# A change to a kernel

A Trainium2 kernel in raw Bass. Each change is traced through the code before it is run; then its result is given, and at the end why.

## The inputs

From the reference program:

~~~python
D_MODEL = 1024
BATCH = 1
SEQ = 1024
DEPTH = 2
ML_HEADS = 4
ML_DK = 64
ML_DV = 128
ML_CHUNK = 64
CONV_K = 4
GLA_HEADS = 4
GLA_DK = 64
GLA_DV = 128
GLA_CHUNK = 64
GLA_LOWRANK = 16
GLA_TAU = 16.0
ML_QK_W = ML_HEADS * ML_DK
ML_V_W = ML_HEADS * ML_DV
GLA_QK_W = GLA_HEADS * GLA_DK
GLA_V_W = GLA_HEADS * GLA_DV
AB_SPLITS = (2 * ML_QK_W, ML_V_W, ML_V_W, ML_HEADS, ML_HEADS, GLA_QK_W, GLA_QK_W, GLA_V_W, GLA_V_W, GLA_LOWRANK)
AB_IN = sum(AB_SPLITS)
AB_OUT = ML_V_W + GLA_V_W
SWA_Q_HEADS = 16
SWA_KV_HEADS = 2
SWA_HEAD_DIM = 64
SWA_GROUP = SWA_Q_HEADS // SWA_KV_HEADS
WINDOW = 128
ROT_DIM = SWA_HEAD_DIM // 4
ROPE_THETA = 500000.0
QKV_W = (SWA_Q_HEADS + 2 * SWA_KV_HEADS) * SWA_HEAD_DIM
N_GROUPS = 4
EXPERTS_PER_GROUP = 8
N_EXPERTS = N_GROUPS * EXPERTS_PER_GROUP
TOP_K = 2
D_FF_EXPERT = 512
MOE_BLOCK = 128
EPS = 1e-6
kernel_name = "hybrid_mlstm_gla_swa_hmoe"
F32 = jnp.float32
~~~

The reference program's inputs, by name, type and shape:

~~~text
x: float32 [1, 1024, 1024]
positions: int32 [1, 1024]
mix_norm: float32 [2, 1024]
ffn_norm: float32 [2, 1024]
final_norm: float32 [1024]
ab_w_in: float32 [1, 1024, 3096]
ab_conv_w: float32 [1, 4, 512]
ab_conv_b: float32 [1, 512]
ml_igate_b: float32 [1, 4]
ml_fgate_b: float32 [1, 4]
ml_head_norm: float32 [1, 512]
gla_w_lr_up: float32 [1, 16, 256]
gla_gate_b: float32 [1, 256]
gla_head_norm: float32 [1, 512]
ab_w_out: float32 [1, 1024, 1024]
swa_w_qkv: float32 [1, 1024, 1280]
swa_b_qkv: float32 [1, 1280]
swa_sinks: float32 [1, 16]
swa_w_o: float32 [1, 1024, 1024]
swa_b_o: float32 [1, 1024]
router_group_w: float32 [2, 1024, 4]
router_group_b: float32 [2, 4]
router_expert_w: float32 [2, 1024, 32]
router_expert_b: float32 [2, 32]
expert_w_gate: float32 [2, 32, 1024, 512]
expert_w_up: float32 [2, 32, 1024, 512]
expert_w_down: float32 [2, 32, 512, 1024]
~~~

## The kernel

This version passes the check below. Parts that the changes do not touch are left out, as marked.

~~~python
from contextlib import ExitStack
import concourse.bass as bass
from concourse import mybir
F32 = mybir.dt.float32
F32R = mybir.dt.float32r
I32 = mybir.dt.int32
U32 = mybir.dt.uint32
ALU = mybir.AluOpType
ACT = mybir.ActivationFunctionType
AX = mybir.AxisListType
ds = bass.ds
P = 128
BANK = 512
# ... lines 14 to 20 left out
Q_HEADS, KV_HEADS, HEAD_DIM, WINDOW = 16, 2, 64, 128
ROT = HEAD_DIM // 4
# ... lines 23 to 25 left out
def bc(ap, axis, n):
    a = ap.unsqueeze(axis)
    shape = list(a.shape)
    shape[axis] = n
    return a.broadcast_to(shape)
class Memory:
    def __init__(self, nc, ctx, prefix, keeper=None):
        self.nc, self.ctx, self.prefix, self.sems = nc, ctx, prefix, []
        if keeper is None:
            ctx.callback(self.clear)
        else:
            self.sems = keeper.sems
    def clear(self):
        if self.sems:
            self.nc.clear_and_free_semaphores(self.sems)
            self.nc.all_engine_barrier()
    def sb(self, name, shape, dtype=F32):
        return self.ctx.enter_context(self.nc.sbuf_tensor(f"{self.prefix}_{name}", shape, dtype))
    def ps(self, name, shape, dtype=F32):
        return self.ctx.enter_context(self.nc.psum_tensor(f"{self.prefix}_{name}", shape, dtype))
    def sem(self, name):
        self.sems.append(self.nc.alloc_semaphore(f"{self.prefix}_{name}"))
        return self.sems[-1]
# ... lines 49 to 66 left out
        self.block_hot, self.work = exact[:, 256:768].rearrange("p (k l n) -> p k l n", k=2, l=LEVELS), x[:, 256:320].rearrange("p (k n) -> p k n", k=2)
        self.none, self.table = x[:, 0:256], x[:, 256:512]
        self.both, self.before = (exact[:, at:at + 128].rearrange("p (t e) -> p t e", t=4) for at in (768, 896))
# ... lines 70 to 102 left out
        last = v.tensor_scalar(R.before[:, 0], R.hot[:, 0, 0], 0.0, None, ALU.mult)
    else:
        last = v.tensor_tensor(R.before[:, t % 4], R.before[:, (t - 1) % 4].bitcast(F32), R.both[:, (t - 1) % 4].bitcast(F32), ALU.add)
# ... lines 106 to 127 left out
        last = v.tensor_scalar(R.slot_hot[:, k], c["iota"][:], R.slot[:, k:k + 1], None, ALU.is_equal)
# ... lines 129 to 134 left out
        last = mm(entered, R.slot_hot[:, k], R.block_hot[:, k].rearrange("p l n -> p (l n)"), start=(k == 0), stop=(k == 1))
# ... lines 136 to 157 left out
def split_tensor(mem, name, shape):
# ... lines 159 to 174 left out
def experts(nc, keeper, c, A, layer, R, logits, weight, u_rows, y_rows, raw, raw_ready, over, after, ahead):
    E, UNITS, RAW, SPLIT = N_EXPERTS, 12, len(raw), 4
# ... lines 177 to 180 left out
    with ExitStack() as ctx:
        mem = Memory(nc, ctx, f"exp{layer}", keeper)
        two = lambda name, shape, dt=F32: [mem.sb(f"{name}{j}", shape, dt) for j in range(2)]
        split = [split_tensor(mem, f"w{s}", [P, 2048]) for s in range(SPLIT)]
# ... lines 185 to 192 left out
        (last_hi, last_lo), hot = split_tensor(mem, "last", [P, 1024]), mem.sb("hot", [P, 8, P], F32R)
# ... lines 194 to 275 left out
        def tensor(pe):
# ... lines 277 to 283 left out
            def multiply(unit, x_parts, k0, K, outs, first, last_unit):
# ... lines 285 to 287 left out
                hi, lo = x_parts
# ... lines 289 to 352 left out
        def scalar(act):
# ... lines 354 to 375 left out
            for half, (turned, done) in enumerate(((first_turned, first_hi), (x_turned_s, x_hi_s))):
                act.wait_ge(turned, 1)
                nc.scalar.activation(x_hi[:, 4 * half:4 * half + 4], x_turned[:, 4 * half:4 * half + 4], ACT.Copy).then_inc(done, 1)
# ... lines 379 to 408 left out
            for cols in row_halves:
                nc.scalar.activation(last_hi[:, cols], y_out[:, cols], ACT.Copy, scale=w_slot[:] if weighted else 1.0).then_inc(last_hi_made, 1)
# ... lines 411 to 413 left out
        def vector(dve):
# ... lines 415 to 417 left out
            def make_lo(unit):
                dve.wait_ge(hi_ready, number(unit) + 1)
                hi, lo = split[split_slot(unit)]
                nc.vector.tensor_tensor(lo[:], raw[raw_slot(unit)][:], hi[:].bitcast(F32), ALU.subtract).then_inc(lo_ready[split_slot(unit)], 1)
            def x_low(e):
                dve.wait_ge(x_hi_s, e + 1)
                nc.vector.tensor_tensor(x_lo[:], x_turned[:], x_hi[:].bitcast(F32), ALU.subtract).then_inc(x_cols_s, 1)
# ... lines 425 to 429 left out
            def hid_low(e):
                dve.wait_ge(hid_hi_s, e + 1)
                nc.vector.tensor_tensor(hid_lo[:], hid_turned[:], hid_hi[:].bitcast(F32), ALU.subtract).then_inc(hid_cols_s, 1)
# ... lines 433 to 437 left out
            v.tensor_tensor(g_shift[:], logits[:, :, 0:4], bc(g_top[:], 2, 4), ALU.subtract).then_inc(shifted, 1)
            make_lo((-1, 8))
            make_lo((-1, 9))
            for half, (made, done) in enumerate(((first_hi, first_lo), (x_hi_s, x_cols_s))):
                part = slice(4 * half, 4 * half + 4)
                dve.wait_ge(made, 1)
                v.tensor_tensor(x_lo[:, part], x_turned[:, part], x_hi[:, part].bitcast(F32), ALU.subtract).then_inc(done, 1)
# ... lines 445 to 509 left out
        def multiply_last(t, outs, first, halves=(0, 1)):
# ... lines 511 to 530 left out
def experts_over(nc, keeper, c, A, layer, R, u_rows, y_rows):
# ... lines 532 to 535 left out
    with ExitStack() as ctx:
        mem = Memory(nc, ctx, f"over{layer}", keeper)
        mem.sb("first", [P, 3 * 2048])
# ... lines 539 to 548 left out
        def each_block(engine, body, first=None, last=None):
# ... lines 550 to 610 left out
        def scalar(act):
            def body(b, e):
# ... lines 613 to 616 left out
                nc.scalar.activation(y[:], y_out[:], ACT.Copy).then_inc(s["y_copied"], 1)
# ... lines 618 to 632 left out
def load_first_units(sp, A, layer, raw, raw_ready, slots=range(6)):
# ... lines 634 to 733 left out
def layer0(nc, c, A, h, row_loads, const_loads, logits, router, gate_rows, u_rows, R, raw_ring, ring_ready, ahead):
    T, SLOTS, RAW, UNITS = 8, 3, 3, 9
    with ExitStack() as ctx:
# ... lines 737 to 744 left out
        with ExitStack() as under:
            u_hi, u_lo = split_tensor(Memory(nc, under, "l0u"), "u", [P, T, 8, P])
# ... lines 747 to 777 left out
        chunks = lambda x: x.rearrange("p (k n) -> p k n", n=P)
# ... lines 779 to 790 left out
        root, scale, square = mem.sb("root", [P, T]), mem.sb("scale", [P, T]), c["causal_add"]
# ... lines 792 to 834 left out
        with nc.Block() as block:
# ... lines 836 to 905 left out
            def _(pool):
# ... lines 907 to 922 left out
                g.tensor_tensor(small_lo, by_kind, small_hi.bitcast(F32), ALU.subtract).then_inc(s["small_split"], 1)
# ... lines 924 to 928 left out
                g.tensor_tensor(alpha_flat, alpha_flat, z_log, ALU.subtract).then_inc(s["la_made"], 1)
# ... lines 930 to 950 left out
                g.tensor_tensor(router[:], router[:], bc(c["ffn_gain0"], 2, 36), ALU.mult).then_inc(s["router_scaled"], 1)
# ... lines 952 to 959 left out
            def _(pe):
# ... lines 961 to 1214 left out
                def count():
                    mm(counted, c["ones_exact"][:], R.both[:, (T - 1) % 4], start=True, stop=False)
                    mm(counted, c["ones_exact"][:], R.before[:, (T - 1) % 4], start=False, stop=True).then_inc(s["counted"], 1)
# ... lines 1218 to 1352 left out
            def _(act):
# ... lines 1354 to 1357 left out
                def x_root(t):
# ... lines 1359 to 1361 left out
                    a.activation(root[:, t:t + 1], c["sums"][:, t:t + 1], ACT.Sqrt, bias=c["eps"][:], scale=1.0 / 1024).then_inc(s["rooted"], 1)
                def u_high(t):
                    act.wait_ge(s["turned_u"], t + 1)
                    a.activation(u_hi[:, t], x_turned[t % 2], ACT.Copy).then_inc(s["u_hi_made"], 1)
                def unit_high(i):
                    before = i - UNITS
# ... lines 1368 to 1370 left out
                    if before >= 0 and before % 8 == 7:
                        act.wait_ge(s["made"], before + 1)
                    elif before >= 0:
                        act.wait_ge(s["unit_done"], 7 * (before // 8) + before % 8 + 1)
                    a.activation(unit_hi[:, place(i)], raw[i % RAW][:], ACT.Copy, scale=c["mix_gain0"][:, i % 8:i % 8 + 1]).then_inc(s["unit_hi_made"], 1)
                def copy_small(half):
# ... lines 1377 to 1380 left out
                    for rows_ in (slice(0, LR_LOW + LOWRANK), slice(IF_HIGH, IF_LOW + 8)):
                        a.activation(small_cols[rows_, half * BANK:(half + 1) * BANK], x[rows_], ACT.Copy).then_inc(s["small_copied"], 1)
# ... lines 1383 to 1433 left out
                a.activation(lexp[:], lexp[:], ACT.Ln, bias=1.0).then_inc(s["gates_log"], 1)
                a.activation(z_log, z_log, ACT.Ln, bias=1.0).then_inc(s["z_logged"], 1)
# ... lines 1436 to 1470 left out
                def copy_k_end(t):
# ... lines 1472 to 1474 left out
                    a.activation(k_end_rows[:], C_[:, 256:512], ACT.Copy).then_inc(s["k_end_copied"], 1)
                def copy_prob(t):
# ... lines 1477 to 1479 left out
                    a.activation(prob_t[:], C_, ACT.Copy).then_inc(s["prob_copied"], 1)
                def w_high(k):
                    act.wait_ge(w_ready[k], 16)
                    a.activation(w_hi[:, k], w_raw[:, k], ACT.Copy, scale=c["y_gain"][:, k:k + 1]).then_inc(s["w_hi_made"], 1)
# ... lines 1484 to 1490 left out
                def copy_gla(t):
                    act.wait_ge(s["gla_made"], t + 1)
                    a.activation(value(t, 1, 0, BANK).rearrange("p (a o d) -> p o a d", a=2, o=2), gla_out, ACT.Copy).then_inc(s["gla_copied"], 1)
                    act.drain()
                def squares(t):
                    for head in range(4):
                        a.activation(square[:], value(t, 1, head * DV, (head + 1) * DV), ACT.Square, accum_out=spread[:, t, 4 + head:5 + head])
                        act.drain()
                    act.wait_ge(s["shifts_made"], t + 1)
                    for head in range(4):
                        a.activation(square[:], value(t, 0, head * DV, (head + 1) * DV), ACT.Square, bias=shift[:, t, head:head + 1],
                                     accum_out=spread[:, t, head:head + 1])
                        act.drain()
                    a.activation(rstd[:, t], spread[:, t], ACT.Sqrt, bias=c["eps"][:], scale=1.0 / DV).then_inc(s["spread_done"], 1)
# ... lines 1505 to 1514 left out
                def out_high(u, half):
# ... lines 1516 to 1518 left out
                    a.activation(o_hi[:, 4 * half:4 * half + 4], chunks(out_bank(u, half)), ACT.Copy).then_inc(s["o_hi_made"], 1)
                def h_root(u):
# ... lines 1521 to 1523 left out
                    a.activation(root[:, u:u + 1], c["sums"][:, u:u + 1], ACT.Sqrt, bias=c["eps"][:], scale=1.0 / 1024).then_inc(s["h_rooted"], 1)
                def router_cols(u, half):
# ... lines 1526 to 1528 left out
                    a.activation(r_cols[:, 4 * half:4 * half + 4], chunks(row_bank(u, half)), ACT.Copy).then_inc(s["r_cols_made"], 1)
                def scale_last_rows():
# ... lines 1531 to 1533 left out
                    a.activation(rows_b, rows_b, ACT.Copy, scale=scale[:, T - 1:T]).then_inc(s["last_rows_scaled"], 1)
# ... lines 1535 to 1580 left out
                for u in range(2):
                    act.wait_ge(ring_ready[u], 16)
                    a.activation(ahead.w_hi[u][:], raw_ring[u][:], ACT.Copy).then_inc(ahead.hi_ready, 1)
            @block.vector
            def _(dve):
                v = nc.vector
                flat = lambda x: x[:].rearrange("p t h -> p (t h)")
                def rows_of(t):
                    dve.wait_ge(s["rooted"], t + 1)
# ... lines 1590 to 1594 left out
                def u_low(t):
                    dve.wait_ge(s["u_hi_made"], t + 1)
                    v.tensor_tensor(u_lo[:, t], x_turned[t % 2], u_hi[:, t].bitcast(F32), ALU.subtract).then_inc(s["u_lo_made"], 1)
                def unit_low(i):
                    dve.wait_ge(s["unit_hi_made"], i + 1)
                    v.scalar_tensor_tensor(unit_lo[:, place(i)], raw[i % RAW][:], c["mix_gain0"][:, i % 8:i % 8 + 1], unit_hi[:, place(i)].bitcast(F32),
                                           ALU.mult, ALU.subtract).then_inc(s["unit_lo_made"], 1)
# ... lines 1602 to 1623 left out
                def mask_r(t):
                    dve.wait_ge(s["spread_made"], t + 1)
                    v.tensor_tensor(shifted[:, t], heads(bank(6 + t % 2)), bc(c["causal_add"][:], 1, 4), ALU.add).then_inc(s["spread_taken"], 1)
# ... lines 1627 to 1687 left out
                v.scalar_tensor_tensor(logf[:], if_rows[:, :, 4:8], 0.0, lexp[:], ALU.min, ALU.subtract).then_inc(s["logf_made"], 1)
# ... lines 1689 to 1694 left out
                v.tensor_tensor(r[:], if_rows[:, :, 0:4], bcum[:], ALU.subtract).then_inc(s["r_made"], 1)
# ... lines 1696 to 1814 left out
                def w_low(k):
                    dve.wait_ge(s["w_hi_made"], k + 1)
                    v.scalar_tensor_tensor(w_lo[:, k], w_raw[:, k], c["y_gain"][:, k:k + 1], w_hi[:, k].bitcast(F32), ALU.mult, ALU.subtract).then_inc(s["w_lo_made"], 1)
                def out_low(u, half):
                    part = slice(4 * half, 4 * half + 4)
                    dve.wait_ge(s["o_hi_made"], 2 * u + half + 1)
                    v.tensor_tensor(o_lo[:, part], chunks(out_bank(u, half)), o_hi[:, part].bitcast(F32), ALU.subtract).then_inc(s["o_lo_made"], 1)
# ... lines 1822 to 1961 left out
def layer1(nc, keeper, before, c, A, h, weight, y_rows, logits, router, u_rows, R, raw_ring, ring_ready, S, ahead):
    n_q, n_kv, half = Q_HEADS * HEAD_DIM, KV_HEADS * HEAD_DIM, ROT // 2
    n_qk, n_heads = n_q + n_kv, Q_HEADS + KV_HEADS
    GROUPS, PER, T = 4, 4, 8
# ... lines 1966 to 1969 left out
    with ExitStack() as ctx:
        ahead.place(nc, 1, keeper)
        with ExitStack() as under:
# ... lines 1973 to 1978 stand in the diff
        o_halves = [(o_hi, o_lo), odd_o]
# ... lines 1980 to 1986 stand in the diff
            w_raw = Memory(nc, under, "l1r", keeper).sb("w_raw", [P, 8, 1024])
        w_lo = mem.sb("w_lo", [P, 8, 1024], F32R)
        with ExitStack() as under:
            late = Memory(nc, under, "l1k", keeper).sb("late", [P, 3, 1024])
        keys, vals = mem.sb("keys", [P, KV_HEADS, T + 1, P]), mem.sb("vals", [P, T, n_kv])
        row_a = mem.sb("row_a", [P, n_qk + n_kv])
        mem.sb("pad", [P, 512])
        with ExitStack() as under:
            first = Memory(nc, under, "l1s", keeper)
            split_work = [first.sb(f"work{j}", [P, 1024], F32R) for j in range(7)]
        work = [mem.sb(f"work{j}", [P, 1024]) for j in range(7)]
        work, split_work = [[x[n] for n in (3, 4, 0, 5, 6, 1, 2)] for x in (work, split_work)]
# ... lines 1999 to 2003 left out
        root, scale, neg_sinks = mem.sb("root", [P, T]), mem.sb("scale", [P, T]), mem.sb("neg_sinks", [P, Q_HEADS])
        top, neg_top, total, sink_part = ([mem.sb(f"{x}{j}", [P, PER]) for j in range(3)] for x in ("top", "neg_top", "total", "sink_part"))
        newton = mem.sb("newton", [P, 1])
        inv = [mem.sb(f"inv{j}", [P, PER]) for j in range(3)]
# ... lines 2008 to 2014 stand in the diff
        r_rows = [q[:, t + 2, 0:1024] for t in range(5)] + [raw_ring[4][:, 0:1024], late[:, 1], late[:, 2]]
        r_cols = chunks(bias_o)
        turned = mem.ps("turned", [P, 8, P])
        wide = [mem.ps(f"wide{j}", [P, 3 * BANK]) for j in range(2)]
        proj = [w[:, 0:2 * BANK] for w in wide]
        k_turn = [w[:, n_qk + n_kv:n_qk + n_kv + P] for w in wide]
        scores, out, product, Q_ = wide[0][:, 0:2 * BANK], wide[0][:, 2 * BANK:], wide[1][:, 0:2 * BANK], wide[1][:, 2 * BANK:]
        four = lambda x: x.rearrange("p (k n) -> p k n", k=4)
        row_bank = lambda u, half: Q_ if u < T - 2 else scores[:, half * BANK:(half + 1) * BANK]
        logits_at = lambda u: Q_[:, 0:36] if u < T - 2 else turned[:, 4 * (u - T + 2), 0:36]
        ranks_at = lambda t: Q_[:, 64:64 + N_EXPERTS] if t < T - 2 else out[:, 64:64 + N_EXPERTS] if t < T - 1 else turned[:, 0, 64:64 + N_EXPERTS]
# ... lines 2026 to 2032 stand in the diff
                 "r_made", "router_scaled", "last_gained", "last_rows_scaled", "logits_made", "chosen", "ranked", "marked", "entered", "counted")
        s = {n: mem.sem(n) for n in names}
# ... lines 2035 to 2039 left out
        part2 = float(np.float32(math.floor((2 * math.pi - part1) * 2 ** 21) / 2 ** 21))
        part3 = 2 * math.pi - part1 - part2
        to_whole = 1.5 * 2.0 ** 23
# ... lines 2043 to 2048 stand in the diff
            for k in (2 * u, 2 * u + 1):
                last = nc.scalar.activation(w_hi[:, k], w_in_raw[u][:, k % 2], ACT.Copy, scale=c["mix_gain1"][:, k:k + 1])
            last.then_inc(s["w_hi_made"], 1)
        def w_low(dve, u):
            dve.wait_ge(s["w_hi_made"], u + 1)
            before.until_last_unit(dve, 6 + u // 2)
            for k in (2 * u, 2 * u + 1):
                last = nc.vector.scalar_tensor_tensor(w_lo[:, k], w_in_raw[u][:, k % 2], c["mix_gain1"][:, k:k + 1], w_hi[:, k].bitcast(F32), ALU.mult, ALU.subtract)
            last.then_inc(s["w_split"], 1)
# ... lines 2058 to 2091 left out
        def sync(sp):
            def load_y(t):
                if t == 1:
                    before.until_all_stored(sp)
                if t == 1:
# ... lines 2097 to 2103 stand in the diff
                    sp.dma_start(y[y_slot(t)][k], pair_rows[:, k]).then_inc(y_ready[y_slot(t)], 16)
            for u in range(4):
                before.until_slot_read(sp, u)
                sp.dma_start(w_in_raw[u], w_in[:, 2 * u:2 * u + 2, 0:1024]).then_inc(w_ready[u], 16)
            before.until_slot_read(sp, 4)
            before.until_rows_stored(sp)
            load_y(0)
            before.until_slot_read(sp, 5)
            sp.dma_start(w_kv, w_in[:, :, n_q:]).then_inc(s["kv_ready"], 16)
            sp.dma_start(row_a[:], broadcast_row(A["swa_b_qkv"][0], P)).then_inc(s["bias_ready"], 16)
# ... lines 2114 to 2120 stand in the diff
            sp.wait_ge(s["qkv_made"], T)
            for u in range(4):
                sp.dma_start(w_raw[:, 2 * u:2 * u + 2], w_o[:, 2 * u:2 * u + 2]).then_inc(w_ready[u], 16)
            sp.wait_ge(s["taken"], 2 * T)
            sp.dma_start(row_a[:, 0:1024], broadcast_row(A["ffn_norm"][1], P)).then_inc(s["gain_ready"], 16)
            for t in range(T):
# ... lines 2127 to 2130 left out
                if t == 3:
                    for j, n in enumerate((2, 1, 1)):
                        sp.wait_ge(stored[j], 16 * n)
                    load_first_units(sp, A, 1, raw_ring, ring_ready, (1, 2))
                if t == 5:
                    sp.wait_ge(stored[1], 32)
                    load_first_units(sp, A, 1, raw_ring, ring_ready, (3,))
# ... lines 2138 to 2145 left out
        def gpsimd(pool):
            g = nc.gpsimd
            before.until_last_rows(pool)
            before.until_rows_stored(pool)
            def rotate(t):
                heads = q[:, t].rearrange("p (h d) -> p h d", d=HEAD_DIM)
                t1, t2 = heads[:, :, 0:half], heads[:, :, half:ROT]
                cos_, sin_ = bc(cos[:, t], 1, n_heads), bc(sin[:, t], 1, n_heads)
# ... lines 2154 to 2158 left out
                g.tensor_tensor(t2, t2, cos_, ALU.mult)
                pool.drain()
                g.tensor_tensor(t1, t1, rot1, ALU.subtract)
# ... lines 2162 to 2167 stand in the diff
                    rotate(t)
                if t == 0:
                    pool.wait_ge(s["bias_o_ready"], 16)
                pool.wait_ge(s["u_turned"], t + 1)
                pool.wait_ge(s["rooted"], t + 1)
                g.tensor_tensor(h[:, t], h[:, t], bias_o, ALU.add).then_inc(s["h_biased"], 1)
            rotate(T - 1)
            pool.wait_ge(s["router_ready"], 32)
            g.tensor_tensor(router[:], router[:], bc(c["ffn_gain1"], 2, 36), ALU.mult).then_inc(s["router_scaled"], 1)
            def inverse_root(u):
                x, y, near = root[:, u:u + 1], scale[:, u:u + 1], newton[:, 0:1]
                pool.wait_ge(s["h_squared"], u + 1)
                g.tensor_scalar(x, c["sums"][:, u:u + 1], 1.0 / 1024, EPS, ALU.mult, ALU.add)
# ... lines 2181 to 2199 left out
        def tensor(pe):
            def turn_first():
                for half, done, signal in ((0, "half_in", "half_turned"), (1, "combined", "u_turned")):
                    pe.wait_ge(s[done], 1)
                    for k in range(4 * half, 4 * half + 4):
                        last = nc.tensor.transpose(turned[:, k], h[:, 0, k * P:(k + 1) * P], c["ident"][:])
# ... lines 2206 to 2212 stand in the diff
            def split_product(out_cols, hi, lo, w_done, part=range(8)):
                for k in part:
                    if w_done is not None:
                        pe.wait_ge(s["w_split"], w_done + k // 2)
                    for b in range(2):
                        cols = slice(b * BANK, (b + 1) * BANK)
                        for n, (x, w) in enumerate(((hi, w_hi), (hi, w_lo), (lo, w_hi))):
                            last = nc.tensor.matmul(out_cols[:, cols], x[:, k], w[:, k, cols], start=(k == 0 and n == 0), stop=(k == 7 and n == 2))
                return last
            def last_rows(t):
                for half in range(2):
# ... lines 2224 to 2232 stand in the diff
                if t >= 2:
                    pe.wait_ge(s["taken"], 2 * t - 2)
                    pe.wait_ge(s["keys_made"], t - 1)
                w_done = 1 if t == 0 else None
                if t == 0:
                    pe.wait_ge(s["half_lo"], 1)
                    pe.wait_ge(s["combined"], 1)
                    split_product(proj[j], u_hi[j], u_lo[j], w_done, range(4))
                    pe.wait_ge(s["lo_made"], 1)
                    split_product(proj[j], u_hi[j], u_lo[j], w_done, range(4, 5))
                else:
                    pe.wait_ge(s["lo_made"], t + 1)
                    split_product(proj[j], u_hi[j], u_lo[j], w_done, range(5))
                turn_u(t + 1)
                split_product(proj[j], u_hi[j], u_lo[j], w_done, range(5, 8))
# ... lines 2248 to 2254 stand in the diff
                if first == 0:
                    pe.wait_ge(s["taken"], 2 * t - 2)
                    pe.wait_ge(s["keys_made"], t - 1)
# ... lines 2258 to 2264 stand in the diff
            def turn_k(t, dst):
                pe.wait_ge(s["rotated"], t + 1)
                if t >= 2:
                    pe.wait_ge(s["keys_made"], t - 1)
                nc.tensor.transpose(dst, q[:, t, n_q:n_qk], c["ident"][:]).then_inc(s["k_turned"], 1)
# ... lines 2270 to 2325 left out
            def project_out(u, b, first, end):
                hi, lo = o_halves[u % 2]
                cols = slice(b * BANK, (b + 1) * BANK)
                for k in range(first, end):
# ... lines 2330 to 2333 left out
                    if u == 0 and b == 0:
                        if k == 0:
                            pe.wait_ge(s["taken"], 2 * T)
                        pe.wait_ge(s["w_split"], 5 + k)
# ... lines 2338 to 2378 left out
            def count():
                nc.tensor.matmul(counted, c["ones_exact"][:], R.both[:, (T - 1) % 4], start=True, stop=False)
                nc.tensor.matmul(counted, c["ones_exact"][:], R.before[:, (T - 1) % 4], start=False, stop=True).then_inc(s["counted"], 1)
# ... lines 2382 to 2431 left out
            spare = wide[1][:, 2 * BANK:]
# ... lines 2433 to 2441 left out
            turn_first_queries()
            project_last(0, 3)
            score(0)
            project_last(3, 5)
            turn_k(T - 2, k_turn[0])
            score(1)
            project_last(5, 7)
            for n in range(T):
                for g in range(GROUPS):
                    G = GROUPS * n + g
                    if 1 < G < LAST - 2:
                        score(G + 2)
                    between(n, g, 0)
                    turn(G)
                    if G == 0:
                        project_last(7, 8)
                        score(2)
                        make_kv(T - 1)
                        score(3)
                        weigh(G)
                    between(n, g, 1)
                    if G > 0:
                        weigh(G)
                    if G == 3:
                        turn_k(T - 1, k_turn[1])
            after_attention()
        def scalar(act):
# ... lines 2469 to 2475 stand in the diff
                act.wait_ge(s["u_turned"], t + 1)
# ... lines 2477 to 2487 stand in the diff
            def exponents(G):
                j, first = G % 3, 0 if G >= GROUPS else P
                act.wait_ge(s["tops_made"], G + 1)
                for i in range(PER):
                    span = slice(i * 2 * P + first, (i + 1) * 2 * P)
                    a.activation(masked[j][:, span], masked[j][:, span], ACT.Exp, bias=neg_top[j][:, i:i + 1], accum_out=total[j][:, i:i + 1])
                a.activation(sink_part[j][:], sink_part[j][:], ACT.Exp).then_inc(s["prob_made"], 1)
            def norm_even(G):
                j, first = G % 3, 0 if G >= GROUPS else P
                act.wait_ge(s["inv_made"], G + 1)
                for i in range(2):
                    span = slice(i * 2 * P + first, (i + 1) * 2 * P)
                    last = a.activation(masked[j][:, span], masked[j][:, span], ACT.Copy, scale=inv[j][:, i:i + 1])
                last.then_inc(s["even_normed"], 1)
            def copy_turned(G):
                if G >= 1:
                    act.wait_ge(s["out_ready"], G)
                for b in range(0 if G >= GROUPS else 1, 2):
# ... lines 2506 to 2510 left out
                    a.activation(prob_t.rearrange("p (k q) -> p k q", q=P)[:, part], turned[:, part], ACT.Copy).then_inc(s["prob_copied" if b else "early_copied"], 1)
            def out_high(G):
# ... lines 2513 to 2516 left out
                a.activation(o_halves[n % 2][0][:, 2 * g:2 * g + 2], out[:, 0:2 * P].rearrange("p (k q) -> p k q", k=2), ACT.Copy).then_inc(s["o_hi_made"], 1)
            def next_queries(G):
                n, g = G // GROUPS, G % GROUPS
                if G == 0:
                    act.wait_ge(s["qkv_made"], T)
                a.activation(q_cols[(n + 1) % 2][:, 2 * g:2 * g + 2], out[:, OUT:BANK].rearrange("p (k q) -> p k q", k=2), ACT.Copy).then_inc(s["q_next"], 1)
            def h_squares(u):
                act.wait_ge(s["h_made"], 2 * u + 2)
                a.activation(r_rows[u] if u + 1 < T else work[0][:], h[:, u], ACT.Square, accum_out=c["sums"][:, u:u + 1]).then_inc(s["h_squared"], 1)
            def router_cols(u, half):
# ... lines 2527 to 2529 left out
                elif half == 0:
                    act.wait_ge(s["r_made"], u)
                a.activation(r_cols[:, 4 * half:4 * half + 4], four(row_bank(u, half)), ACT.Copy).then_inc(s["r_cols_made"], 1)
            def scale_last_rows():
                rows_b = chunks(r_rows[T - 1])[:, :, 0:64]
                act.wait_ge(s["last_gained"], 1)
                act.wait_ge(s["h_scaled"], T)
                a.activation(rows_b, rows_b, ACT.Copy, scale=scale[:, T - 1:T]).then_inc(s["last_rows_scaled"], 1)
            w_high(act, 2)
            for half, done, signal in ((0, "half_turned", "half_hi"), (1, "u_turned", "hi_made")):
                part = slice(4 * half, 4 * half + 4)
                act.wait_ge(s[done], 1)
                a.activation(u_hi[0][:, part], turned[:, part], ACT.Copy).then_inc(s[signal], 1)
# ... lines 2543 to 2556 stand in the diff
            norm_even(0)
            exponents(1)
            for G in range(LAST):
                g, w = G % GROUPS, G // GROUPS - 2
                if w >= 0 and g < 2:
                    router_cols(w, g)
                copy_turned(G)
                if G == 0:
                    norm_even(1)
                    exponents(2)
                if G in W_O_HIGH_AT:
                    w_o_high(W_O_HIGH_AT[G][0])
                out_high(G)
                if G < LAST - GROUPS:
                    next_queries(G)
# ... lines 2572 to 2579 left out
            for u in (T - 2, T - 1):
# ... lines 2581 to 2583 left out
                a.activation(root[:, u:u + 1], c["sums"][:, u:u + 1], ACT.Sqrt, bias=c["eps"][:], scale=1.0 / 1024).then_inc(s["h_rooted"], 1)
# ... lines 2585 to 2587 left out
            for u in range(2):
                act.wait_ge(ring_ready[u], 16)
                a.activation(ahead.w_hi[u][:], raw_ring[u][:], ACT.Copy).then_inc(ahead.hi_ready, 1)
        def vector(dve):
# ... lines 2592 to 2599 left out
            def rows_in(t):
# ... lines 2601 to 2604 left out
                v.scalar_tensor_tensor(h[:, t], y[j][1], weight[:, 1, t:t + 1], h[:, t], ALU.mult, ALU.add).then_inc(s["rows_in" if t == 0 else "combined"], 1)
            def last_in():
                dve.drain()
                for half, signal in enumerate(("half_in", "combined")):
                    cols = slice(half * BANK, (half + 1) * BANK)
                    dve.wait_ge(s["last_in"], half + 1)
                    v.scalar_tensor_tensor(h[:, 0, cols], proj[0][:, cols], before.w_last[:, 0:1], h[:, 0, cols], ALU.mult, ALU.add).then_inc(s[signal], 1)
            def scale_of(t):
                dve.wait_ge(s["rooted"], t + 1)
                v.reciprocal(scale[:, t:t + 1], root[:, t:t + 1])
                dve.drain()
            def w_o_low(k):
                dve.wait_ge(s["w_hi_made"], k + 5)
                v.tensor_tensor(w_lo[:, k], w_raw[:, k], w_hi[:, k].bitcast(F32), ALU.subtract).then_inc(s["w_split"], 1)
            def first_low():
                dve.wait_ge(s["combined"], 1)
                for half, done, signal in ((0, "half_hi", "half_lo"), (1, "hi_made", "lo_made")):
                    part = slice(4 * half, 4 * half + 4)
                    dve.wait_ge(s[done], 1)
                    v.tensor_tensor(u_lo[0][:, part], turned[:, part], u_hi[0][:, part].bitcast(F32), ALU.subtract).then_inc(s[signal], 1)
            def u_low(t):
                dve.wait_ge(s["hi_made"], t + 1)
                v.tensor_tensor(u_lo[t % 2], turned[:], u_hi[t % 2].bitcast(F32), ALU.subtract).then_inc(s["lo_made"], 1)
            def take_qkv(t):
                dve.wait_ge(s["qkv_made"], t + 1)
                if t == 0:
                    dve.wait_ge(s["bias_ready"], 16)
                v.scalar_tensor_tensor(q[:, t], wide[t % 2][:, 0:n_qk], scale[:, t:t + 1], row_a[:, 0:n_qk], ALU.mult, ALU.add).then_inc(s["taken"], 1)
                v.scalar_tensor_tensor(vals[:, t], wide[t % 2][:, n_qk:n_qk + n_kv], scale[:, t:t + 1], row_a[:, n_qk:], ALU.mult, ALU.add)\
                    .then_inc(s["taken"], 1)
# ... lines 2635 to 2667 left out
            def out_low(G):
                n, g = G // GROUPS, G % GROUPS
                hi, lo = o_halves[n % 2]
# ... lines 2671 to 2674 left out
                v.tensor_tensor(lo[:, 2 * g:2 * g + 2], out[:, 0:2 * P].rearrange("p (k q) -> p k q", k=2), hi[:, 2 * g:2 * g + 2].bitcast(F32), ALU.subtract).then_inc(s["o_lo_made"], 1)
# ... lines 2676 to 2725 left out
            rows_in(0)
            last_in()
            first_low()
            w_low(dve, 1)
            w_low(dve, 2)
# ... lines 2731 to 2736 stand in the diff
                if t + 1 < T:
                    u_low(t + 1)
                if 2 * t + 2 < T:
                    rows_in(2 * t + 2)
# ... lines 2741 to 2743 left out
                if 2 * t + 3 < T:
                    rows_in(2 * t + 3)
# ... lines 2746 to 2749 left out
            for G in range(LAST):
                n, g = G // GROUPS, G % GROUPS
                u, w = n - 1, n - 2
                if G == 0 or G == LAST - 2:
                    denominators(G + 1)
                if G == 0:
                    mask(2)
                    mask(3)
                if 1 < G < LAST - 2:
                    mask(G + 2)
                if 0 < G < LAST - 2:
                    denominators(G + 1)
                if G < LAST - 1:
                    out_low(G)
                if G == 0:
                    take_qkv(T - 1)
                if G == 3:
                    store_keys(T - 1, k_turn[1])
                if g == 0 and w >= 0:
                    residual(w, 1)
                    if w >= 1:
                        choose_two(w - 1)
# ... lines 2772 to 2820 left out
    S.sync, S.gpsimd, S.tensor, S.scalar, S.vector, S.sync_early, S.scalar_early, S.vector_early = sync, gpsimd, tensor, scalar, vector, sync_early, scalar_early, vector_early
    S.until_first_tile = until_first_tile
def finish(nc, keeper, before, c, A, h, weight, y_rows, out, S):
    T, ACC, both = 8, 4, (2, 4, 6)
    with ExitStack() as ctx:
# ... lines 2826 to 2828 left out
        scale, root = mem.sb("scale", [P, T]), mem.sb("root", [P, T])
# ... lines 2830 to 2833 left out
        diag_made, summed, combined, rooted, gain_ready, made, stored = (
            mem.sem(x) for x in ("diag_made", "summed", "combined", "rooted", "gain_ready", "made", "stored"))
# ... lines 2836 to 2851 left out
        def tensor(pe):
            mm = nc.tensor.matmul
            def rows(t):
# ... lines 2855 to 2859 left out
                if t >= ACC:
                    pe.wait_ge(combined, t - ACC + 1)
# ... lines 2862 to 2866 left out
            def last_rows(t):
                if t == 0:
                    before.until_last_rows(pe)
                before.multiply_last(t, [acc[t % ACC][:, 0:BANK], acc[t % ACC][:, BANK:]], False).then_inc(summed, 1)
# ... lines 2871 to 2883 left out
        def scalar(act):
            for t in range(T):
                act.wait_ge(combined, t + 1)
                nc.scalar.activation(junk[:], h[:, t], ACT.Square, accum_out=c["sums"][:, t:t + 1])
                act.drain()
                nc.scalar.activation(root[:, t:t + 1], c["sums"][:, t:t + 1], ACT.Sqrt, bias=c["eps"][:], scale=1.0 / 1024).then_inc(rooted, 1)
        def vector(dve):
# ... lines 2891 to 2895 left out
            def combine(t):
                dve.wait_ge(summed, t + 1)
                nc.vector.tensor_tensor(h[:, t], h[:, t], acc[t % ACC][:], ALU.add).then_inc(combined, 1)
            def normed(t):
                if t == 0:
                    dve.wait_ge(gain_ready, 16)
                dve.wait_ge(rooted, t + 1)
# ... lines 2903 to 2914 left out
    S.sync, S.gpsimd, S.tensor, S.scalar, S.vector, S.sync_early, S.scalar_early, S.vector_early = sync, gpsimd, tensor, scalar, vector, sync_early, scalar_early, vector_early
def program(nc, A, out):
# ... lines 2917 to 2919 left out
    with ExitStack() as ctx:
# ... lines 2921 to 2931 left out
        with ExitStack() as life:
            keeper, second = Memory(nc, life, "mid"), Stage()
# ... lines 2934 to 2936 left out
        with ExitStack() as life:
            keeper, second = Memory(nc, life, "end"), Stage()
# ... lines 2939 to 2959 left out
~~~

## The check

Each version is built for the chip and then run in the instruction-level simulator with its race detector on. The run must end, and the outputs must be finite and agree with the reference within bounds. A version can fail by a data race, a semaphore race, a deadlock, NaN or inf, wrong values, a read of memory that it has not written, or a refusal by the build. The simulator fills memory that was never written with NaN and refuses most reads of bytes that still belong to an earlier tile.

## Change 1, to the kernel above

~~~diff
--- before.py
+++ after.py
@@ -1973,6 +1973,12 @@
             first = Memory(nc, under, "l1o", keeper)
             first.sb("before", [P, 5 * 2048])
             o_hi, o_lo = split_tensor(first, "o", [P, 8, P])
+        with ExitStack() as under:
+            first = Memory(nc, under, "l1v", keeper)
+            first.sb("before", [P, 4 * 2048])
+            kv_first = first.sb("kv_first", [P, 1024], F32R)
+            first.sb("bias", [P, 1024])
+            kv_low = first.sb("kv_low", [P, 8, 256], F32R)
         mem = Memory(nc, ctx, "l1", keeper)
         with ExitStack() as under:
             odd_o = split_tensor(Memory(nc, under, "l1p", keeper), "o", [P, 8, P])
@@ -1980,7 +1986,7 @@
         q = mem.sb("q", [P, T, n_qk])
         mem.sb("ring_rest", [P, 6 * 2048 - T * n_qk])
         w_in_raw = [raw_ring[u][:].rearrange("p (k n) -> p k n", k=2) for u in range(4)]
-        squares, bias_o = raw_ring[4][:, 0:1024], raw_ring[4][:, 1024:2048]
+        bias_o = raw_ring[4][:, 1024:2048]
         w_kv = raw_ring[5][:].rearrange("p (k n) -> p k n", k=8)
         w_hi = mem.sb("w_hi", [P, 8, 1024], F32R)
         with ExitStack() as under:
@@ -2008,7 +2014,8 @@
         R.scratch(work[6][:], split_work[6][:], turning[:, 0:384])
         chunks = lambda x: x.rearrange("p (k n) -> p k n", k=8)
         heads4 = lambda x: x.rearrange("p (h b n) -> p h b n", h=PER, b=2)
-        u_cols = chunks(work[1][:])
+        kv_high = [x.rearrange("p (k n) -> p k n", k=4) for x in (kv_first[:], split_work[1][:])]
+        kv_hi, kv_lo = lambda k: kv_high[k // 4][:, k % 4], lambda k: kv_low[:, k]
         u_hi, u_lo = ([chunks(split_work[first + 2 * j][:]) for j in range(2)] for first in (3, 4))
         q_cols, prob_t = [chunks(work[j][:]) for j in range(2)], work[2][:]
         masked = [work[n][:] for n in (3, 4, 5)]
@@ -2026,7 +2033,7 @@
         entered_at = lambda t: (out if t in (T - 3, T - 1) else Q_)[:, 128:128 + TABLE]
         counted = product[:, 0:N_EXPERTS]
         names = ("pos_ready", "bias_ready", "bias_o_ready", "kv_ready", "router_ready", "gain_ready", "reduced", "sines", "tables",
-                 "rows_in", "last_in", "half_in", "half_turned", "half_hi", "half_lo", "combined", "rooted", "u_turned", "hi_made", "f_made", "lo_made", "kv_scaled", "w_hi_made", "w_split",
+                 "rows_in", "last_in", "half_in", "half_turned", "half_hi", "half_lo", "combined", "rooted", "u_turned", "hi_made", "lo_made", "kv_hi_made", "kv_lo_made", "w_hi_made", "w_split",
                  "qkv_made", "taken", "rotated", "h_biased", "k_turned", "keys_made", "q_turned", "q_copied",
                  "scored", "masked_made", "tops_made", "prob_made", "inv_made", "even_normed", "odd_normed", "early_turned", "early_copied", "prob_turned", "prob_copied", "out_ready", "q_next",
                  "o_hi_made", "o_lo_made", "o_made", "h_made", "h_squared", "h_rooted", "h_scaled", "r_rows_made", "r_turned", "r_cols_made",
@@ -2043,6 +2050,7 @@
         y = [[raw_ring[n][:, k * 1024:(k + 1) * 1024] for k in range(2)] for n in (4, 2, 3)]
         y.insert(1, [work[0][:], work[2][:]])
         y_slot = lambda t: 0 if t == 0 else 1 + (t - 1) % 3
+        squares = lambda t: bias_o if t == 0 else y[y_slot(t)][0] if t < 4 else work[0][:]
         def w_high(act, u):
             act.wait_ge(w_ready[u], 16)
             before.until_last_unit(act, 4 + u // 2)
@@ -2097,7 +2105,9 @@
                     sp.wait_ge(s["combined"], 1)
                 elif t in (2, 3):
                     sp.wait_ge(s["w_split"], t + 1)
-                elif t >= 4:
+                elif t in (4, 5, 6):
+                    sp.wait_ge(s["rooted"], t - 2)
+                elif t == 7:
                     sp.wait_ge(s["combined"], t - 2)
                 pair_rows = y_rows[256 * t:256 * t + 256, :].rearrange("(p k) d -> p k d", k=2)
                 for k in range(2):
@@ -2114,7 +2124,7 @@
             for t in range(1, T):
                 load_y(t)
                 if t == 2:
-                    sp.wait_ge(s["rows_in"], 1)
+                    sp.wait_ge(s["rooted"], 1)
                     sp.dma_start(bias_o, broadcast_row(A["swa_b_o"][0], P)).then_inc(s["bias_o_ready"], 16)
                     sp.dma_start(router[:, :, 0:4], A["router_group_w"][1].rearrange("(k p) n -> p k n", p=P)).then_inc(s["router_ready"], 16)
                     sp.dma_start(router[:, :, 4:36], A["router_expert_w"][1].rearrange("(k p) n -> p k n", p=P)).then_inc(s["router_ready"], 16)
@@ -2162,6 +2172,11 @@
                 g.tensor_tensor(t2, t2, rot2, ALU.add)
                 pool.drain()
                 pool.sem_inc(s["rotated"], 1)
+            pool.wait_ge(s["kv_hi_made"], 1)
+            late_kv = w_kv[:, 4:8]
+            g.tensor_tensor(late_kv, late_kv, bc(c["mix_gain1"][:, 4:8], 2, 2 * n_kv), ALU.mult)
+            pool.drain()
+            g.tensor_tensor(kv_low[:, 4:8], late_kv, kv_high[1].bitcast(F32), ALU.subtract).then_inc(s["kv_lo_made"], 1)
             pool.wait_ge(s["tables"], 1)
             for t in range(T):
                 if t < T - 1:
@@ -2206,7 +2221,7 @@
                     last.then_inc(s[signal], 1)
             def turn_u(t):
                 pe.wait_ge(s["combined"], t + 1)
-                pe.wait_ge(s["f_made"], t)
+                pe.wait_ge(s["lo_made"], t)
                 for k in range(8):
                     last = nc.tensor.transpose(turned[:, k], h[:, t, k * P:(k + 1) * P], c["ident"][:])
                 last.then_inc(s["u_turned"], 1)
@@ -2224,9 +2239,10 @@
                     before.until_last_rows(pe, half + 1)
                     before.multiply_last(t, [proj[0][:, half * BANK:(half + 1) * BANK]], True, (half,)).then_inc(s["last_in"], 1)
             def make_kv(t):
-                pe.wait_ge(s["f_made"], t + 1)
+                hi, lo = u_hi[t % 2], u_lo[t % 2]
                 for k in range(8):
-                    last = nc.tensor.matmul(wide[t % 2][:, n_q:n_qk + n_kv], u_cols[:, k], w_kv[:, k], start=(k == 0), stop=(k == 7))
+                    for n, (x, w) in enumerate(((hi, kv_hi), (hi, kv_lo), (lo, kv_hi))):
+                        last = nc.tensor.matmul(wide[t % 2][:, n_q:n_qk + n_kv], x[:, k], w(k), start=(k == 0 and n == 0), stop=(k == 7 and n == 2))
                 last.then_inc(s["qkv_made"], 1)
             def project(t):
                 j = t % 2
@@ -2248,7 +2264,7 @@
                 if t >= 1:
                     turn_k(t - 1, k_turn[(t - 1) % 2])
                 if t == 0:
-                    pe.wait_ge(s["kv_scaled"], 1)
+                    pe.wait_ge(s["kv_lo_made"], 2)
                 make_kv(t)
             def project_last(first, end):
                 t = T - 1
@@ -2258,7 +2274,7 @@
                     pe.wait_ge(s["lo_made"], T)
                 split_product(proj[1], u_hi[1], u_lo[1], None, range(first, end))
             def turn_first_queries():
-                pe.wait_ge(s["f_made"], T)
+                pe.wait_ge(s["lo_made"], T)
                 for k in range(8):
                     last = nc.tensor.transpose(turned[:, k], q[:, 0, k * P:(k + 1) * P], c["ident"][:])
                 last.then_inc(s["q_turned"], 1)
@@ -2469,7 +2485,9 @@
             a = nc.scalar
             def root_of(t):
                 act.wait_ge(s["combined"], t + 1)
-                a.activation(squares, h[:, t], ACT.Square, accum_out=c["sums"][:, t:t + 1])
+                if t >= 4:
+                    act.wait_ge(s["combined"], T)
+                a.activation(squares(t), h[:, t], ACT.Square, accum_out=c["sums"][:, t:t + 1])
                 act.drain()
                 a.activation(root[:, t:t + 1], c["sums"][:, t:t + 1], ACT.Sqrt, bias=c["eps"][:], scale=1.0 / 1024).then_inc(s["rooted"], 1)
             def u_high(t):
@@ -2477,11 +2495,6 @@
                 if t >= 2:
                     act.wait_ge(s["qkv_made"], t - 1)
                 a.activation(u_hi[t % 2], turned[:], ACT.Copy).then_inc(s["hi_made"], 1)
-            def u_copy(t):
-                act.wait_ge(s["lo_made"], t + 1)
-                if t >= 1:
-                    act.wait_ge(s["qkv_made"], t)
-                a.activation(u_cols, turned[:], ACT.Copy).then_inc(s["f_made"], 1)
             def w_o_high(k):
                 act.wait_ge(w_ready[k // 2], 32)
                 a.activation(w_hi[:, k], w_raw[:, k], ACT.Copy).then_inc(s["w_hi_made"], 1)
@@ -2543,14 +2556,12 @@
             w_high(act, 3)
             act.wait_ge(s["kv_ready"], 16)
             for k in range(8):
-                last = a.activation(w_kv[:, k], w_kv[:, k], ACT.Copy, scale=c["mix_gain1"][:, k:k + 1])
-            last.then_inc(s["kv_scaled"], 1)
-            u_copy(0)
+                last = a.activation(kv_hi(k), w_kv[:, k], ACT.Copy, scale=c["mix_gain1"][:, k:k + 1])
+            last.then_inc(s["kv_hi_made"], 1)
             root_of(0)
             for t in range(1, T):
                 root_of(t)
                 u_high(t)
-                u_copy(t)
             act.wait_ge(s["q_turned"], 1)
             a.activation(q_cols[0], turned[:], ACT.Copy).then_inc(s["q_copied"], 1)
             exponents(0)
@@ -2731,6 +2742,10 @@
             rows_in(1)
             w_low(dve, 3)
             cosines()
+            dve.wait_ge(s["kv_hi_made"], 1)
+            for k in range(4):
+                last = v.scalar_tensor_tensor(kv_lo(k), w_kv[:, k], c["mix_gain1"][:, k:k + 1], kv_hi(k).bitcast(F32), ALU.mult, ALU.subtract)
+            last.then_inc(s["kv_lo_made"], 1)
             for t in range(T):
                 if t >= 1:
                     take_qkv(t - 1)
~~~

### Trace

1. Hunks, in order.
 - Allocation "l1v": 4*2048 words of padding, `kv_first` (1024), "bias" (1024), `kv_low` (2048).
 - `squares` loses its fixed buffer; `bias_o` stays.
 - `u_cols` on work[1] goes; `kv_high` = `kv_first` and `split_work[1]`, with `kv_hi`/`kv_lo` accessors.
 - Semaphores: `f_made`, `kv_scaled` out; `kv_hi_made`, `kv_lo_made` in.
 - `squares(t)`: bias_o, then y slots, then work[0].
 - `load_y` waits for 4, 5, 6, 7; the bias_o load waits on `rooted`.
 - Pool makes `kv_low[:, 4:8]`.
 - `turn_u`, `make_kv`, `project`, `turn_first_queries`: waits and operands; `make_kv` now has 24 matmuls on u_hi/u_lo.
 - ACT: `root_of` gains a wait, `u_copy` goes, the gain scaling writes `kv_hi`.
 - DVE makes `kv_lo` 0..3.

2. Addresses. The "l1v" block opens at the base where `q` later starts. `q` is 8*1152 = 9216 words and `ring_rest` fills to 6*2048, so the names describe the ring lying under q. On that layout `kv_first` is 8192..9216 (raw_ring[4] first half, inside q[:,7] = 8064..9216), "bias" is bias_o, and `kv_low` is 10240..12288, which is `w_kv`. The low part is then an elementwise in-place update. No growth in space.

3. Does writing `kv_first` hit y tile 0, held in raw_ring[4]? ACT has passed `act.wait_ge(s[done], 1)` for "half_turned" and "u_turned". PE gave those after `half_in`/`combined`, which DVE gives after `rows_in(0)` and `dve.drain()`. Ordered. On the other end, q[:,7] is written by `take_qkv(T-1)` after `qkv_made` 8, that is after `make_kv(7)`. Closed.

4. Low parts. ACT incs `kv_hi_made` on the eighth activation; ScalarE is strict FIFO and w_kv is read by all eight before it. DVE takes k 0..3 and Pool k 4..7 after that wait, on disjoint columns. Pool multiplies, drains, subtracts. Both inc `kv_lo_made`; PE waits 2, which needs both. No ambiguity. All operands are SBUF, so Pool is legal; `kv_first`, `kv_low` and split_work are F32R for the matmul.

5. `turned` in PSUM: is it overwritten too early without `f_made`? `turn_u(t)` waits `lo_made` t. `first_low` gives one and each `u_low` one; `u_low(t-1)` waits `hi_made` t. At t=1, 1; at t=4, 4; the queries wait 8. Both readers of `turned` are finished. Closed.

6. u_hi/u_lo reuse while projecting: `u_high(t)` waits `qkv_made` t-1 for t>=2, so at t=2 it waits `make_kv(0)`, the last reader of parity 0. `u_low(t)` follows `hi_made`. In `project(t)`, `lo_made` t+1 was waited before `make_kv(t)`. Closed for t=0..6.

7. Squares and loads. t=0 writes bias_o after `combined` 1; the bias DMA waits `rooted` 1. t=1,2,3 write work[0], raw_ring[2], raw_ring[3] first halves; loads 4, 5, 6 into slots 1, 2, 3 wait `rooted` 2, 3, 4. Load 7 into slot 1 waits `combined` 5, so tile 4 has been read. For t>=4 ACT writes work[0] after `combined` 8, which is after tile 7 was read.

8. Can `combined` 8 be reached before root_of(4)? DVE does rows_in(0), (1) before its loop, (2), (3) at t=0, (4), (5) at t=1, (6), (7) at t=2. Iteration 2 needs `take_qkv(1)` (`qkv_made` 2) and `u_low(3)` (`hi_made` 4); ACT does `u_high(3)` before root_of(4). Load 6 needs `rooted` 4, from root_of(3), which needs `combined` 4. Pool needs `rooted` 5 only at its t=4 trip. No cycle in the printed lines; lines 2741 to 2743 are left out.

9. work[1] as `kv_high[1]`: written by ACT after `u_turned` 1, read by `make_kv` until t=7. Its next use, q_cols[1], is written by `next_queries(0)` after `qkv_made` T. Closed. Who else writes what `make_kv` newly reads?

10. For t=7 `make_kv` reads `u_hi[1]` and `u_lo[1]`. With `for first in (3, 4)` and `first + 2 * j`, u_hi[1] is split_work[5] and u_lo[1] is split_work[6]. work and split_work receive the same permutation `(3, 4, 0, 5, 6, 1, 2)` and the scope of split_work has closed before work is placed, so split_work[5] and work[5] share bytes. `masked = [work[n][:] for n in (3, 4, 5)]`, hence masked[2] is u_hi[1]. `exponents` uses `masked[G % 3]`, so group 2 uses masked[2].

11. Is the write of masked[2] held until `make_kv(7)`? PE order at G=0: `project_last(7, 8)`, `score(2)`, `make_kv(T - 1)`, `score(3)`, `weigh(G)`. DVE order at G=0: `denominators(1)`, `mask(2)`, `mask(3)`, `out_low(0)`, and only then `take_qkv(T - 1)`, with its wait for `qkv_made` 8. mask(2) consumes the scores of `score(2)`. That matmul sits before `make_kv(7)`, so its increment says nothing about `make_kv(7)` having read u_hi[1]. Before the change it covered `project_last(7, 8)`, the last reader of u_hi[1] then; `make_kv` read u_cols in work[1].

12. Could another chain hold it? denominators(1) follows ACT's exponents(1), which precedes `next_queries(0)`, the printed ACT wait on `qkv_made` T. Nothing printed on DVE before mask(2) depends on `make_kv(7)`. The body of `mask` is left out, so an extra wait there cannot be excluded, but it would have had no purpose while `make_kv` read work[1]. mask(2) can therefore write work[5] while 24 matmuls, 16 of them with u_hi[1], are reading it.

13. The matching cases: masked[0] and masked[1] are work[3] and work[4], parity 0, last read by `make_kv(6)` ahead of score(0) on the PE. Those are ordered, as matmuls complete in program order. u_lo[1] is work[6], the routing scratch, not masked.

14. Weighing: the allocations, low parts, loads and waits of steps 3 to 9 close. The remaining fault is the write-after-read between `make_kv(7)` and mask(2) on work[5], unordered on every schedule by the printed lines. Wrong values could follow, but the detector meets the race first. Forecast: a data race in SBUF.

Verdict before the run: it fails with a data race (chance of passing: 10 in 100).

### Result

The version failed with a data race.

~~~text
RaceCondition: Single-core race (core 0)
WRITE(l1_work1) without proper synchronization with prior op READ(l1s_work1) which is PE instruction #5845, but this WRITE is only synchronized with PE instructions through #5840.
Prior Instruction I-7529 :  PE Matmult out=[dt.float32@l1_wide1_set+1024:[[1536, 128], [1, 256]]] in=[dt.float32r@l1v_kv_low_set+256:[[2048, 128], [1, 256]], dt.float32r@l1s_work1_set+128:[[1024, 128], [1, 128]]] start_tensor_calc=False stop_tensor_calc=False tile_size=(128, 128) tile_position=(0, 0) 
Current Instruction I-10551 : DVE TensorScalarPtr wait:S[l1_scored]>=3 out=[dt.float32@l1_work1_set+128:[[1024, 128], [256, 4], [1, 128]]] in=[dt.float32@l1_wide0_set+128:[[1536, 128], [256, 4], [1, 128]], 0.125, dt.float32@base_swa_add_set+128:[[256, 128], [0, 4], [1, 128]]] op0=AluOpType.mult reverse0=False op1=AluOpType.add reverse1=False apply_transpose=False is_tensor_scalar_addr=False is_scalar_tensor_tensor=True is_tensor_tensor_scan=False negate_second_output=False  update:S[l1_masked_made]++1
~~~

## Trying a fix

Step 11 found it: the DVE write waiting for `S[l1_scored]>=3` is mask(2) into masked[2], `l1_work1`. The read at #5845 is `make_kv(7)` on u_hi[1], `l1s_work1`, beyond #5840. Issuing `make_kv(T - 1)` before `score(2)` makes the third scored increment cover it.

~~~diff
--- before.py
+++ after.py
@@ -2472,6 +2472,6 @@
                     if G == 0:
                         project_last(7, 8)
+                        make_kv(T - 1)
                         score(2)
-                        make_kv(T - 1)
                         score(3)
                         weigh(G)
~~~

Matmuls complete in order, so `scored` 3 now follows all 24 reads by `make_kv(7)`. That call holds no wait of its own; its PSUM columns were freed by `taken` 12 and `keys_made` 6 in `project_last(0, 3)`, its operands were already awaited, and `out_high(0)`, which reuses `kv_low`, likely still follows `weigh(0)`. No count or space changes. The risk is a second race hidden behind the first in left-out lines; passing is likely. Chance of passing: 85 in 100.

The patched version passed the check.

The pass confirms that with `make_kv(T - 1)` ahead of `score(2)` the race is gone and no further fault shows in the simulator; the patched version was not run on a chip. The patch cures the fault, keeps the whole change, and gives up the overlap of `make_kv(7)` with mask(2). `take_qkv(T - 1)` placed before `mask(2)` on DVE would order the pair too. The forecast's "likely" on `out_high(0)` rests on left-out lines.

## Why change 1 failed

On the PE, an increment given by a matmul shows the end of the matmuls issued up to it and of none issued later. mask(2) waited for `scored` 3, which `score(2)` gives ahead of `make_kv(7)`, so its write to the bytes of `u_hi[1]` was not ordered after the reads of that call. Before the change `make_kv` read `u_cols`, which mask(2) does not write.

The results on a chip could be wrong: the Trainium skill's architecture page calls unsynced concurrent access by independent engines a real hazard, and late K/V products could take masked scores as input.

The trace in hindsight. Steps 10 and 11 decided it, and both hold. Step 12 left open an extra wait inside the unprinted body of `mask`; the message settles it, since the instruction waits on `l1_scored` alone and its synchronization with the PE ends before the named read. Step 12 is wrong in having 24 matmuls read work[5]: the 16 with `u_hi[1]` read it and the other eight read `u_lo[1]`. By the message mask(2) writes only four of its eight 128-word blocks, those of k = 1, 3, 5 and 7, so eight of the 16 meet the write. Step 2's layout rested on buffer names, and step 8 on printed lines with lines of the loop left out; the patched version keeps both and passed, which supports them. No second fault showed.

To carry over. When a change makes a late matmul read a buffer whose bytes another name reuses, find the later writes under that name and check that each is ordered, by its own wait or by one ordered before it, after an increment given by that matmul or by a later one in the PE's order, or after an explicit drain of the PE that follows that matmul.
